# A change to a kernel

A Trainium2 kernel in raw Bass. Each change is traced through the code before it is run; then its result is given, and at the end why.

## The inputs

From the reference program:

~~~python
D_MODEL = 1024
BATCH = 1
SEQ = 512
DEPTH = 2
N_META = 16
BLOCK = 128
A_HEADS = 8
A_HEAD_DIM = 64
IDX_HEADS = 8
IDX_DIM = 64
TOPK_MAX = 256
N_BUCKETS = 32
MAX_DISTANCE = 128
B_HEADS = 4
B_QK_DIM = 128
B_V_DIM = 256
ROPE_BASE = 10000.0
C_HEADS = 16
C_HEAD_DIM = 64
D_FF = 2816
CONV_WIDTH = 3
EPS = 1e-6
A_Q = A_HEADS * A_HEAD_DIM
A_IQ = IDX_HEADS * IDX_DIM
B_QK = B_HEADS * B_QK_DIM
B_V = B_HEADS * B_V_DIM
EVEN_SPLITS = [A_Q, A_Q, A_Q, A_IQ, IDX_DIM, IDX_HEADS, B_QK, B_QK, B_V, B_V]
EVEN_IN = sum(EVEN_SPLITS)
EVEN_OUT = A_Q + B_V
C_W = C_HEADS * C_HEAD_DIM
ODD_IN = 3 * C_W
DEPTH_2 = 1
HEAD_DIM = 64
FOX_HEADS = 4
FOX_W = FOX_HEADS * HEAD_DIM
CONV_W = 256
CONV_K = 3
MLSTM_HEADS = 4
MLSTM_W = MLSTM_HEADS * HEAD_DIM
MLSTM_CHUNK = 64
SWA_Q_HEADS = 8
SWA_KV_HEADS = 2
SWA_W = SWA_Q_HEADS * HEAD_DIM
SWA_KV_W = SWA_KV_HEADS * HEAD_DIM
WINDOW = 128
Q_BLOCK = 128
REL_BUCKETS = 32
REL_MAX_DIST = 128
N_BRANCH = 4
IN_COLS = sum(SPLIT_SIZES)
def setup_inputs(seed=0):
    out = dict(first_inputs(seed))
    for name, value in second_inputs(seed + 1).items():
        if name != "x":
            out[name + "_2"] = value
    return out
def setup_inputs(seed=0):
    import zlib
    import numpy as np
    out = dict(_drawn_inputs(seed))
    spreads = {}
    factors = {'ffn_conv_b': 5.952,
     'fox_q_gain_2': 6.751,
     'fox_k_gain_2': 8.0,
     'mlstm_i_bias_2': 200.0,
     'mlstm_h_gain_2': 3.963,
     'swa_q_gain_2': 8.0,
     'swa_k_gain_2': 8.0,
     'swa_sinks_2': 171.665,
     'rel_bias_2': 2.968}
    for name, (base, spread) in spreads.items():
        noise = np.random.default_rng([zlib.crc32(name.encode()), seed]).standard_normal(out[name].shape)
        drawn = base * np.exp(spread * noise) if base else spread * noise
        out[name] = __import__('jax').numpy.asarray(drawn.astype(out[name].dtype))
    for name, factor in factors.items():
        out[name] = (out[name] * factor).astype(out[name].dtype)
    return out
~~~

## The kernel

This version passes the check below. Parts that the changes do not touch are left out, as marked.

~~~python
from contextlib import ExitStack, contextmanager
import numpy as np
import concourse.bass as bass
from concourse import mybir
F32 = mybir.dt.float32
F32R = mybir.dt.float32r
ALU = mybir.AluOpType
ACT = mybir.ActivationFunctionType
AX_X = mybir.AxisListType.X
P = 128
D = 1024
KB = D // P
META = 16
# ... lines 14 to 18 left out
T2 = SEQ
# ... lines 20 to 45 left out
        self.sem, self.made, self.read = sem, Count(), {}
    def by(self, ins, k=1):
        ins.then_inc(self.sem, k)
        self.made.step(k)
    def reader(self, who):
        return self.read.setdefault(who, Count())
    def take(self, eng, who, k=1):
        eng.wait_ge(self.sem, self.reader(who).step(k))
    def last(self, eng):
        eng.wait_ge(self.sem, self.made.value())
# ... lines 56 to 61 left out
def make_plan():
    plan, at = {}, 0
# ... lines 64 to 73 left out
    for l in range(3):
# ... lines 75 to 84 left out
        for c, (_, n) in enumerate(CHUNKS):
# ... lines 86 to 94 left out
    at = 0
# ... lines 96 to 103 left out
CONSTS = {"ident": (0, 128), "ones": (128, 128), "causal": (256, 512), "causalT": (768, 128)}
NCONST = 896
EXTRA = {}
def lay_extra():
# ... lines 108 to 114 stand in the diff
NEXTRA = lay_extra()
KEYTILE = [(s, min(P, T1 - P * s)) for s in range(5)]
PIECES = [(4, 512, 528), (3, 384, 528), (2, 256, 528), (1, 128, 528), (0, 264, 528), (0, 0, 264)]
TILE_AT = [0, 528, 928, 1200, 1344]
TRI = 1360
def program(nc, xT, w_all, params, consts, extra, sinks, relb1, relb2, scratch, out):
    ctx = ExitStack()
    with ctx:
        def sb(name, shape, dt=F32):
            return ctx.enter_context(nc.sbuf_tensor(name, shape, dt))
        def sem(name):
            return ctx.enter_context(nc.semaphore(name))
        def signal(name):
            return Signal(sem(name))
        ps = ctx.enter_context(nc.psum_tensor("ps", [P, 8, 512], F32))
# ... lines 130 to 145 left out
        with nc.sbuf_tensor("Yf", [P, 2 * YW], F32) as Yf:
# ... lines 147 to 153 left out
        ARENA = 17040
        with nc.sbuf_tensor("arena_r", [P, ARENA], F32R) as arena_r:
            pass
        arena = sb("arena", [P, ARENA])
        def param(name, c=0, rows=P):
            a = PARAMS[name][0] + c
            return par[0:rows, a:a + 1]
# ... lines 161 to 163 left out
        ident, ones, causal, causalT = (const(n) for n in ("ident", "ones", "causal", "causalT"))
        class Cut:
            def __init__(self, at=0, arena=arena):
                self.at, self.arena = at, arena
                self.end = 2 * YW if arena is Yf else ARENA
            def __call__(self, words, rows=P, **dims):
                v = self.arena[0:rows, self.at:self.at + words]
                self.at += words
# ... lines 172 to 187 left out
        y_ready = signal("y_ready")
        sq_made, sq_used, rms_sum, rms_std = (signal(n) for n in ("sq_made", "sq_used", "rms_sum", "rms_std"))
        n_hi = signal("n_hi")
# ... lines 191 to 196 stand in the diff
            "hn_sq", "hn_sum", "hn_std", "hn_done", "v_made", "v_copied", "tb_copied", "tb_lo", "idx_dup",
            "idx_dup_read", "p_scores", "p_lo", "p_logits", "p_exp", "p_scaled", "p_turned", "p_copied", "p_av",
            "p_hi", "row_log", "row_scan", "bc_made", "bc_copied", "m_w", "m_wd", "m_s", "m_a", "m_o", "m_ss",
            "m_std", "mg_sum", "mg_hi", "memset_done", "stage_dve", "o_used", "row_done", "gain_both", "rs_first",
# ... lines 201 to 207 stand in the diff
        block = ctx.enter_context(nc.Block())
        @contextmanager
        def loop(eng, trips, counts):
# ... lines 211 to 231 left out
        def pe_first(pe, units, T, before=None, both=False):
            js, ns = unit(*units[3])
            xh, xl = normed(T)
            for group in [(k, units[:3]) for k in range(KB)] + [(k, units[3:]) for k in range(KB)]:
# ... lines 236 to 238 left out
                for stage, b in group[1]:
# ... lines 240 to 246 left out
                    for part, (w, x) in enumerate(((wh, xh), (wh, xl), (wl, xh))):
                        for h, (c0, c1) in enumerate(spans(T, b)):
                            mm = pe.matmul(ps[:, 2 * j + h, 0:c1 - c0], w[:, j, k, :], moving(x, k, c0, c1),
                                           start=(k == 0 and part == 0), stop=(k == KB - 1 and part == 2))
# ... lines 251 to 261 left out
        def three_products(pe, bank, j, k, x, blk, first, last, T=T1):
            for part, (w, x_) in enumerate(((wh, x[0]), (wh, x[1]), (wl, x[0]))):
                for h, (c0, c1) in enumerate(halves(T)):
                    mm = pe.matmul(ps[:, bank + h, 0:c1 - c0], w[:, j, k, :], moving(x_, blk, c0, c1),
                                   start=(first and part == 0), stop=(last and part == 2))
            return mm
        def woven_group(pe, u, k, bank, before, x=None, last=KB - 1, T=T1):
# ... lines 269 to 275 left out
        def woven_evac(v, u, bank, dst, scale=1.0):
            v.wait_ge(unit_done[u % 4], u // 4 + 1)
            o, src, r = cols(dst, T1), ps[:, bank:bank + 2, 0:264], cols(rs_view(T1), T1)
# ... lines 279 to 287 left out
        def pe_units(pe, stage, T, src=None, blocks=tuple(range(KB)), groups=None, only=None, start=0, ready=None):
            sh, sl = src if src else normed(T)
            def body(i):
                for b in (range(stage.units) if only is None else only):
# ... lines 292 to 295 left out
                    gs = groups(b) if groups else [(0, (sh, sl), list(enumerate(blocks)))]
                    for bank, (sh_, sl_), ks in gs:
                        for at, (k, blk) in enumerate(ks):
                            if ready is not None and b == 0:
                                pe.wait_ge(y_ready.sem, ready + k + 1)
                            for part, (w, x) in enumerate(((wh, sh_), (wh, sl_), (wl, sh_))):
                                for h, (c0, c1) in enumerate(spans(T, b)):
                                    mm = pe.matmul(ps[:, 2 * j + h + bank, 0:c1 - c0], w[:, j, k, :],
                                                   moving(x, blk, c0, c1), start=(at == 0 and part == 0),
                                                   stop=(at == len(ks) - 1 and part == 2))
# ... lines 306 to 311 left out
        def rs_view(T):
            return Yf[:, KB * T1:KB * T1 + T] if T != T2 else arena[:, ARENA - T2:ARENA]
        def evac_units(v, stage, T, dst, scale=1.0, only=None):
            r = cols(rs_view(T), T)
            for b in (range(stage.units) if only is None else only):
                j, n = unit(stage, b)
                v.wait_ge(unit_done[j], n)
                o = cols(dst[:, b, :], T)
# ... lines 320 to 325 left out
        def evac_trip(v, stage, i, dst, n):
            for b in range(n):
                j, k = unit(stage, b, i)
                v.wait_ge(unit_done[j], k)
                v.tensor_tensor(dst[:, b], acc(j, T2), rs_view(T2), ALU.mult).then_inc(acc_free[j], 1)
        def split_hi(act, j, landed):
            act.wait_ge(raw_landed[j // 2], landed)
            act.activation(wh[:, j], raw[:, j // 2, :, P * (j % 2):P * (j % 2) + P], ACT.Copy).then_inc(hi_split, 1)
# ... lines 334 to 341 left out
        def evac_act(act, stage, T, dst, func, only=None):
            for b in (range(stage.units) if only is None else only):
# ... lines 344 to 346 left out
                sig["gate_act"].by(act.activation(dst[:, b, :], dst[:, b, :], func))
# ... lines 348 to 357 left out
        YBLK = {T: (lambda part, T=T: part[:, 0:(KB if T == T1 else 10) * T].rearrange("p (b t) -> p b t", t=T))
# ... lines 359 to 365 left out
        def rsqrt(act, done, dst, src, bias, scale):
            acts.by(act.activation(dst, src, ACT.Ln, bias=bias, scale=scale))
            acts.last(act)
            done.by(act.activation(dst, dst, ACT.Exp, scale=-0.5))
        def norm_pe(pe, T, j, both):
            views = norm_views(T, both)
            sq_used.take(pe, "pe", KB)
            for h, (c0, c1) in enumerate(halves(T)):
                mm = pe.matmul(ps[:, 2 * j + h, 0:c1 - c0], ones, views[1][:, c0:c1], start=True, stop=True)
            if both:
                mm = pe.matmul(ps[:, 2 * j + 1, :], ones, views[3], start=True, stop=True)
            rms_sum.by(mm)
        def norm_act(act, stage, T, off, gain, first, then=None, both=False):
# ... lines 379 to 381 left out
            for b in range(KB):
# ... lines 383 to 394 left out
                n_hi.by(act.activation(normed(T)[0][:, b], norm_cols(x, T), ACT.Copy, scale=param(gain, b)))
# ... lines 396 to 419 left out
        def norm_dve(v, stage, T, off, gain, first, both=False):
            views = norm_views(T, both)
            xh, xl = normed(T)
            for b in range(KB + 1):
                if b < KB and stage is not None:
                    residual_unit(v, stage, T, off, b // 4, b % 4)
                if b:
                    c = b - 1
                    n_hi.take(v, "dve")
                    h_ready.by(v.scalar_tensor_tensor(out=xl[:, c], in0=norm_cols(X[:, c, off:off + T], T),
                                                      scalar=param(gain, c), in1=xh[:, c].bitcast(F32),
                                                      op0=ALU.mult, op1=ALU.subtract))
# ... lines 432 to 458 left out
        def ffn_act(act, l):
# ... lines 460 to 462 left out
            for c, (m0, n) in enumerate(CHUNKS):
# ... lines 464 to 467 left out
                with loop(act, n // 2, counts) as i:
# ... lines 469 to 476 left out
                    for mm in range(2):
                        j, k = unit(st, 2 + mm, i)
                        act.wait_ge(acc_free[j], k)
                        sig["prod_hi"].by(act.activation(
                            YBLK[TU](Yh)[:, bass.ds(i * 2 + mm, 1), :].rearrange("p a n -> p (a n)"), t[:, mm],
                            ACT.Copy))
# ... lines 483 to 487 left out
        def ffn_dve(v, l, off):
# ... lines 489 to 493 left out
            for c, (m0, n) in enumerate(CHUNKS):
# ... lines 495 to 502 left out
                with loop(v, n // 2, counts) as i:
# ... lines 504 to 531 left out
                    for mm in range(2):
# ... lines 533 to 536 left out
                        y_ready.by(v.tensor_tensor(YBLK[TU](Yl)[:, yb, :].rearrange("p a n -> p (a n)"), t[:, mm],
                                                   YBLK[TU](Yh)[:, yb, :].rearrange("p a n -> p (a n)").bitcast(F32),
                                                   ALU.subtract))
# ... lines 540 to 542 left out
        def ffn_pe(pe, l):
            T, TU = FFN_T[l]
            pe_first(pe, [(PLAN[f"ffn{l}_up0"], b) for b in range(4)], T)
            for c, (m0, n) in enumerate(CHUNKS):
# ... lines 547 to 550 left out
        def turn_pe(pe, jobs, between=None, base=6, first=0):
            for n, (parts, _) in enumerate(jobs, first):
# ... lines 553 to 555 left out
                for src, col, *at in parts:
# ... lines 557 to 561 left out
        def flip_over(pe, dst, src, at=0):
            p, f = src.shape
            if f == P and p == P:
                return pe.transpose(dst, src, ident)
            return pe.matmul(dst, src, ident[at:at + p, at:at + p], start=True, stop=True)
# ... lines 567 to 571 left out
        def centred_copy(act, d, job, q, base):
            for rows, _, dst in job[1]:
                for hh in range(2):
                    src, x = ps[0:rows, base + q, 256 * hh:256 * hh + 256], dst[:, 256 * hh:256 * hh + 256]
# ... lines 576 to 651 left out
        def pairs_views(cut, tail, width=T1):
            L, PT = cut(4 * width, a=2, h=2), cut(2 * 640, h=2)
            D, small = tail(4 * P, a=2, h=2), tail(20)
# ... lines 655 to 797 left out
        def dsa_cases(d):
            cases = []
            for i, (q0, q1) in enumerate(QTILE):
                R, K = q1 - q0, P * i + META
                for b in range(4):
# ... lines 803 to 827 left out
                    rows = P if i else META
# ... lines 829 to 903 left out
        def dsa_act(act):
# ... lines 905 to 907 left out
            act.dma_start(d["cap"], extra[:, a:a + P]).then_inc(tables_landed.sem, 16)
# ... lines 909 to 931 left out
        def dsa_dve(v):
# ... lines 933 to 958 left out
            dst = [(d["vT"], 1.0), (d["q"], 64 ** -0.5), (d["k"], 1.0)]
            for tick in range(TICKS):
                if tick == 4:
                    tables_split(v, d["tables"]["hank"], *d["TBhl"])
                    v.wait_ge(tables_landed.sem, 16)
# ... lines 964 to 1123 left out
        def ret_first_pe(pe):
# ... lines 1125 to 1127 left out
            for n in range(4):
                for k in range(KB if n < 3 else 0):
                    woven_group(pe, u + n + 1, k, G0_BANK[n + 1], u + n - 1)
                if n == 0:
                    pe.wait_ge(tables_landed.sem, RET_TABLES[0])
# ... lines 1133 to 1136 left out
        def ret_pe(pe, g, fill):
# ... lines 1138 to 1156 left out
            if g:
                pe.wait_ge(tables_landed.sem, RET_TABLES[1])
# ... lines 1159 to 1205 left out
        def ret_first_act(act):
            d = ret_views()
            for name, dst, n in (("cos", d["cos"], T1), ("sin", d["sin"], T1), ("rot", d["rot"], P),
                                 ("decay", d["decay"].rearrange("p b t -> p (b t)"), 2 * T1)):
                a = EXTRA[name][0]
                act.dma_start(dst, extra[:, a:a + n]).then_inc(tables_landed.sem, 16)
            evac_act(act, PLAN["b_g0"], T1, d["G"], ACT.Silu)
        def ret_act(act, g, fill):
            d = ret_views()
            act.preload_act_table_set("natural_log_exp_and_others")
            if g:
                act.wait_ge(sig["ret_a"].sem, 12)
                a = EXTRA["decay"][0] + 2 * T1
                act.dma_start(d["decay"].rearrange("p b t -> p (b t)"), extra[:, a:a + 2 * T1])\
                   .then_inc(tables_landed.sem, 16)
# ... lines 1221 to 1267 left out
        def ret_lo(v, d, g, hh):
            for b in range(2):
                i = ret_block(g, 2 * hh + b)
                v.wait_ge(sig["ret_hi"].sem, 4 * g + 2 * hh + b + 1)
                sig["ret_lo"].by(v.tensor_tensor(YBLK[T1](Yl)[:, i], d["t"][:, b], YBLK[T1](Yh)[:, i].bitcast(F32),
                                                 ALU.subtract))
        def ret_first_dve(v):
            d = ret_views()
            for n in range(4):
                woven_evac(v, PLAN["b_g0"].first + n, G0_BANK[n], d["G"][:, n, :])
                if n == 0:
                    v.wait_ge(tables_landed.sem, RET_TABLES[0])
                rot_dve(v, d, 0, n, ROT_BANK[n])
        def ret_dve(v, g, fill):
# ... lines 1282 to 1289 left out
            if g:
                v.wait_ge(tables_landed.sem, RET_TABLES[1])
# ... lines 1292 to 1350 left out
        def stick_views():
# ... lines 1352 to 1360 left out
            return dict(V=V, start=start, vT=vT, keep=keep, rest=rest, AT=AT, AX=AX)
        def by_head(ap, x, at=0):
            w = STEP_WIDTH[x]
            return ap[:, at:at + 2 * w].rearrange("p (h n) -> p h n", h=2)
        def o_sums(rows, c0, c1):
            return ps[rows, A_BANK, 508 + c0:508 + c1] if c1 <= LEAD else ps[rows, A_BANK + 1, c0 - LEAD:c1 - LEAD]
# ... lines 1367 to 1403 left out
        def stick_turn(pe, d, m):
# ... lines 1405 to 1412 left out
            for slot, at in enumerate(STEP_SLOTS[x]):
# ... lines 1414 to 1416 left out
        def stick_av(pe, d, m):
# ... lines 1418 to 1421 left out
            for t, tiles in STEP_AV[x]:
                c0, c1 = (0, LEAD) if t < 0 else (LEAD + P * t, LEAD + P * t + P)
                for i, (s, slot) in enumerate(tiles):
# ... lines 1425 to 1477 left out
        def stick_act(act):
            d = stick_views()
            split_after(act, PLAN["c_v"], range(8))
            a, w = EXTRA["stickstart"]
            act.dma_start(d["start"], extra[:, a:a + w]).then_inc(tables_landed.sem, 16)
# ... lines 1483 to 1486 left out
            for n in range(STEPS + 2):
# ... lines 1488 to 1500 left out
                if x == 1 and n >= 4:
                    act.wait_ge(sig["o_used"].sem, n - 1)
                    sig["oT_hi"].by(act.activation(rest_cols(Yh, b - 1), o_sums(slice(0, P), LEAD, T3), ACT.Copy))
                if x == 2 and n < STEPS:
                    act.wait_ge(sig["o_used"].sem, n - 1)
                    sig["lead_hi"].by(act.activation(lead_cols(Yh, b), o_sums(slice(0, P), 0, LEAD), ACT.Copy))
                if 0 <= n - 1 < STEPS:
# ... lines 1508 to 1512 left out
                    if e:
                        act.activation(d["AX"][:, 0:e], ps[:, A_BANK, 0:e], ACT.Copy)
                    sig["a_copied"].by(act.activation(d["AT"], ps[:, bank:bank + 2, :], ACT.Copy))
# ... lines 1516 to 1522 left out
        def stick_dve(v):
# ... lines 1524 to 1530 left out
            for x, w in enumerate(STEP_WIDTH):
# ... lines 1532 to 1534 left out
            v.wait_ge(tables_landed.sem, 16 + 80 + 16)
            for n in range(STEPS + 2):
# ... lines 1537 to 1546 left out
                if x == 1 and n >= 4:
                    v.wait_ge(sig["oT_hi"].sem, b)
                    sig["oT_lo"].by(v.tensor_tensor(rest_cols(Yl, b - 1), o_sums(slice(0, P), LEAD, T3),
                                                    rest_cols(Yh, b - 1).bitcast(F32), ALU.subtract))
                if x == 2 and n < STEPS:
                    v.wait_ge(sig["lead_hi"].sem, b + 1)
                    sig["lead_lo"].by(v.tensor_tensor(lead_cols(Yl, b), o_sums(slice(0, P), 0, LEAD),
                                                      lead_cols(Yh, b).bitcast(F32), ALU.subtract))
# ... lines 1555 to 1557 left out
        WOVEN = PLAN["woven"].first
# ... lines 1559 to 1567 left out
        def fill_dve(v, u, k):
            if k == KB - 1:
                dst, scale = fill_outs()[u - WOVEN]
                v.wait_ge(unit_done[u % 4], u // 4 + 1)
                src = ps[:, fill_bank(u), :]
                if scale == 1.0:
                    ins = v.tensor_tensor(dst, src, rs_view(T2), ALU.mult)
                else:
                    ins = v.scalar_tensor_tensor(out=dst, in0=src, scalar=scale, in1=rs_view(T2), op0=ALU.mult,
                                                 op1=ALU.mult)
                ins.then_inc(acc_free[u % 4], 1)
        def fill_outs():
            d = b2_views()
            outs = [(d["mo"][:, b], 1.0) for b in range(2)] + [(d["sv"], 1.0)]
            outs += [(d["m_vT"][:, b], 1.0) for b in range(2)] + [(d["m_q"][:, b], 64 ** -0.5) for b in range(2)]
# ... lines 1583 to 1596 stand in the diff
            wide = lambda word0, n: at(word0, n * T2, a=n)
            blocks = lambda *places: [at(word0, T2) for word0 in places]
            return dict(
                consts, rows=at(0, T2, rows=68), M=at(512, T2, rows=4), u=at(1024, T2, rows=4),
                f_V=at(3072, 1024, t=4), NC=at(4096, 2048, h=4), f_L=at(6144, 2048, a=2, h=2),
                f_PT=at(8192, 1024, h=2), f_D=at(9216, 512, a=2, h=2), z=at(9728, T2, rows=68),
                l=at(10240, T2, rows=64), one=at(10752, T2, rows=64), f_sq=wide(6144, 2), f_rs=wide(7168, 2),
# ... lines 1604 to 1613 left out
                hi=Cut(2560, arena_r)(8 * T2, b=8), lo=Cut(6656, arena_r)(8 * T2, b=8))
# ... lines 1615 to 1618 left out
        def hn_sum(pe, n, sq, ring, bank):
# ... lines 1620 to 1622 left out
            sig["hn_sum"].by(pe.matmul(ps[:, bank + n % 2, :], b2_views()["blockones"], sq[:, n % ring], start=True,
# ... lines 1624 to 1630 left out
                  e / 64)
        def hn_apply(v, n, x, gain, rs, ring):
            v.wait_ge(sig["hn_std"].sem, hn_base[ring] + n + 1)
            sig["hn_done"].by(v.scalar_tensor_tensor(out=x, in0=x, scalar=gain, in1=rs[:, n % ring], op0=ALU.mult,
# ... lines 1635 to 1641 stand in the diff
        def fox_cases(d):
            cases = []
            for t in range(4):
                for b in range(2):
# ... lines 1646 to 1656 left out
                    cases.append(dict(
                        R=P, K=K, scores=scores, src=[ps[:, hh, 0:K] for hh in range(2)],
                        add=[d["NC"][:, 2 * b + hh, 0:K] for hh in range(2)], tiles=tiles,
                        copies=[(d["f_PT"][:, :, 0:K], ps[:, T_BANK:T_BANK + 2, 0:K])],
                        yh=YBLK[T2](Yh)[:, b, q0:q0 + P], yl=YBLK[T2](Yl)[:, b, q0:q0 + P], sink=None))
# ... lines 1662 to 1670 stand in the diff
        def fox_pe(pe, fill):
            d = b2_views()
            pe_first(pe, [(PLAN[n], b) for n in ("f_v", "f_q") for b in range(2)], T2, both=True)
            for n in ("f_k", "f_small"):
# ... lines 1675 to 1677 left out
            pe.wait_ge(tables_landed.sem, TB1 + 16 * len(CONSTS2) + 16)
            turn_pe(pe, v_jobs(d["f_vT"], d["f_V"], T2, 2), lambda n: fill(1))
            for n in range(4):
                hn_sum(pe, n, d["f_sq"], 2, 0)
                fill(2)
            sig["row_scan"].take(pe, "pe")
            sig["u_made"].by(pe.matmul(ps[0:4, 2, :], d["selu"], d["rows"], start=True, stop=True))
# ... lines 1685 to 1691 stand in the diff
            turned_all(pe, "pe")
            pairs_pe(pe, fox_cases(d), fox_pairs(d), DSA_STEPS, fox_fill(fill))
        def fox_act(act, fill):
            d = b2_views()
            for n in ("f_v", "f_q", "f_k"):
                split_after(act, PLAN[n], range(2))
# ... lines 1698 to 1704 stand in the diff
            act.activation(d["ident_r"], ident, ACT.Copy)
            act.activation(d["causal_r"], causal[:, 384:512], ACT.Copy)
            j, n = unit(PLAN["f_small"], 0)
            act.wait_ge(acc_free[j], n)
            split_hi(act, j, (n + 1) * 16)
            bias = par[64:68, PARAMS["rowbias"][0]:PARAMS["rowbias"][0] + 1]
            sig["row_bias"].by(act.activation(d["rows"][64:68], d["z"][64:68], ACT.Identity, bias=bias))
# ... lines 1712 to 1717 left out
            sig["row_log"].by(act.activation(d["l"], d["l"], ACT.Ln, bias=1.0))
            fill(8)
            turn_copy(act, "act", v_jobs(d["f_vT"], d["f_V"], T2, 2))
            items = fox_items(d)
# ... lines 1722 to 1739 stand in the diff
                if n == 6 and part:
                    sig["mo_den"].take(act, "act")
                    acts.by(act.activation(d["mo"], d["mo"], ACT.Ln))
# ... lines 1743 to 1745 left out
        def fox_dve(v, fill):
# ... lines 1747 to 1757 left out
            dve.by(v.scalar_tensor_tensor(out=d["l"], in0=d["z"][0:64], scalar=0.0, in1=d["l"], op0=ALU.min,
                                          op1=ALU.subtract))
            dve.last(v)
            sig["row_bias"].take(v, "dve")
            sig["row_scan"].by(v.tensor_tensor_scan(d["rows"][0:64], d["one"], d["l"], 0.0, ALU.mult, ALU.add))
# ... lines 1763 to 1775 stand in the diff
                if n == 4:
                    sig["mo_exp"].take(v, "dve")
                    sig["mo_den"].by(v.tensor_scalar(d["mo"], d["mo"], CAP, 1.0, ALU.min, ALU.add))
            pairs_dve(v, fox_cases(d), fox_pairs(d), DSA_STEPS, fox_fill(fill), between)
        MP = [(b, s) for b in range(2) for s in range(4)]
        def mlstm_turns(d):
            rows = [(d["u"][:, P * t:P * t + P], 4 * t) for t in range(4)]
            return [(rows, [(P, (0, 16), d["ue"])])] + v_jobs(d["m_vT"], d["m_V"], T2, 2)
# ... lines 1784 to 1792 left out
        def mlstm_av(pe, d, n):
# ... lines 1794 to 1797 left out
            for bank in (O_AT, O_AT + 1):
                for hh in range(2):
                    w = d["m_V"][:, s, P * b + 64 * hh:P * b + 64 * hh + 64] if bank == O_AT else ones[:, 0:64]
                    mm = pe.matmul(ps[64 * hh:64 * hh + 64, bank, P * s:T2], w, d["AT"][:, n % 2, hh, 0:T2 - P * s],
                                   start=(s == 0), stop=(s == 3), skip_group_check=True)
            sig["m_o"].by(mm)
        def mlstm_sum(pe, d, b):
            pe.wait_ge(sig["m_sq"].sem, b + 1)
            sig["m_ss"].by(pe.matmul(ps[:, O_AT + 1, :], d["blockones"], d["sq"], start=True, stop=True))
# ... lines 1807 to 1820 stand in the diff
            for n in range(9):
                if n < 8:
                    mlstm_z(pe, d, n)
                    fill(4)
# ... lines 1825 to 1834 left out
        def mlstm_w(act, d, n):
# ... lines 1836 to 1839 left out
            for hh in range(2):
                h = 2 * b + hh
                ins = act.activation(d["W"][:, n % 2, hh, 0:T2 - P * s], d["NC"][:, h, P * s:T2], ACT.Exp,
                                     bias=d["ue"][:, 4 * s + h:4 * s + h + 1])
# ... lines 1844 to 1854 left out
        def mlstm_hi(act, d, b):
            act.wait_ge(sig["m_y"].sem, b + 1)
            sig["m_hi"].by(act.activation(YBLK[T2](Yh)[:, 4 + b], d["h"], ACT.Copy))
        def swa_items(d):
            return d["s_q"] + [d["s_k"]]
        def mlstm_act(act, fill):
            d = b2_views()
            sig["bc_made"].take(act, "act")
            sig["bc_copied"].by(act.activation(d["NC"], ps[:, 0:4, :], ACT.Copy))
# ... lines 1864 to 1870 left out
            sig["sink_neg"].last(act)
# ... lines 1872 to 1920 left out
        def mlstm_lo(v, d, b):
            v.wait_ge(sig["m_hi"].sem, b + 1)
            sig["m_lo"].by(v.tensor_tensor(YBLK[T2](Yl)[:, 4 + b], d["h"], YBLK[T2](Yh)[:, 4 + b].bitcast(F32),
                                           ALU.subtract))
        def mlstm_dve(v, fill):
            d = b2_views()
            v.wait_ge(tables_landed.sem, TB1 + 16 * len(CONSTS2) + 16)
            sig["sink_neg"].by(v.tensor_scalar(d["sink"], d["sink"], -1.0, None, ALU.mult))
            sig["sink_neg"].last(v)
# ... lines 1930 to 1949 left out
        def swa_cases(d):
            cases = []
            for b in range(4):
                for t in range(4):
# ... lines 1954 to 1963 left out
                    cases.append(dict(
                        R=P, K=K, scores=scores, src=[ps[:, hh, 0:K] for hh in range(2)],
                        add=[d["TB"][:, b + 4 * hh, 0:K][:, ::-1] for hh in range(2)], tiles=tiles,
                        copies=[(d["s_PT"][:, :, 0:K], ps[:, T_BANK:T_BANK + 2, 0:K])], sink=[d["sink"][:, b + 4 * hh:b + 4 * hh + 1] for hh in range(2)],
                        yh=YBLK[T2](Yh)[:, 6 + b, q0:q0 + P], yl=YBLK[T2](Yl)[:, 6 + b, q0:q0 + P]))
            return cases
        def swa_pairs(d):
            return dict(L=d["s_L"], PT=d["s_PT"], D=d["s_D"], **pairs_small(d["small"]))
# ... lines 1972 to 1974 left out
        def swa_fill(fill, last=None):
            def work(n, part):
                if n < SWA_STEPS:
                    fill((3, 0)[part])
                elif last is not None and part and n < SWA_STEPS + 2:
# ... lines 1980 to 1993 left out
        def swa_act(act, fill):
# ... lines 1995 to 2004 left out
            def between(n, part):
                more(n, part)
                if n in (6, 11) and part:
                    b = n // 6 - (n == 6)
                    sig["cv_tmp"].take(act, "act")
                    sig["cv_hi"].by(act.activation(YBLK[T2](Yh)[:, 2 + b], d["cc"][:, b], ACT.Copy))
# ... lines 2011 to 2027 left out
        def conv_lo(v, d, b):
            sig["cv_hi"].take(v, "dve")
            lo = YBLK[T2](Yl)[:, 2 + b]
            sig["cv_lo"].by(v.tensor_tensor(lo, d["cc"][:, b], YBLK[T2](Yh)[:, 2 + b].bitcast(F32), ALU.subtract))
# ... lines 2032 to 2051 left out
        def merge_first(pe, i):
# ... lines 2053 to 2060 left out
            for at, (k, blk) in enumerate(ks):
# ... lines 2062 to 2086 left out
        def merge_act(act):
            d = b2_views()
            for i in range(4):
# ... lines 2090 to 2098 left out
                for mm in range(2):
                    sig["mg_sum"].take(act, "act")
                    sig["mg_hi"].by(act.activation(d["hi"][:, 2 * i + mm], d["MG"][:, mm], ACT.Copy))
        def merge_dve(v):
            d = b2_views()
            t, MG = d["t"], d["MG"]
            for i in range(4):
# ... lines 2106 to 2113 left out
                for mm in range(2):
                    for a, (b, bank) in enumerate(((mm, 0), (mm, 1), (2 + mm, 0), (2 + mm, 1))):
# ... lines 2116 to 2132 left out
                for mm in range(2):
                    sig["mg_hi"].take(v, "dve")
                    y_ready.by(v.tensor_tensor(d["lo"][:, 2 * i + mm], MG[:, mm], d["hi"][:, 2 * i + mm].bitcast(F32),
                                               ALU.subtract))
                y_ready.last(v)
        @block.sync
        def _(sp):
# ... lines 2140 to 2149 left out
            sp.dma_start(cst[:, :], consts).then_inc(cst_landed, 16)
# ... lines 2151 to 2166 left out
        def _(pool):
            pool.memset(eps[:, 0:1], EPS).then_inc(pool_zero, 1)
            pool.memset(eps[:, 1:2], 64 * EPS).then_inc(pool_zero, 1)
            def split_lo(i):
                for j in range(4):
                    pool.wait_ge(hi_split, i * 4 + (j + 1))
                    pool.tensor_tensor(wl[:, j], raw[:, j // 2, :, P * (j % 2):P * (j % 2) + P],
                                       wh[:, j].bitcast(F32), ALU.subtract).then_inc(split_ready[j], 1)
# ... lines 2175 to 2247 left out
def bucket(n):
# ... lines 2249 to 2251 left out
    return np.where(n < 16, n, np.minimum(large, 31))
def const_arrays():
    c = np.zeros((P, NCONST), np.float32)
    e = np.zeros((P, NEXTRA), np.float32)
    p, f = np.arange(P)[:, None], np.arange(P)[None, :]
    def put(a, table, name, v):
        at = table[name][0]
        a[:v.shape[0], at:at + v.shape[1]] = v
    put(c, CONSTS, "ident", (p == f).astype(np.float32))
    put(c, CONSTS, "ones", np.ones((P, P), np.float32))
    put(c, CONSTS, "causal", np.concatenate([np.zeros((P, 384)), np.where(f > p, NEG, 0.0)], 1))
    put(c, CONSTS, "causalT", np.where(p > f, NEG, 0.0))
    put(e, EXTRA, "cap", np.where(f <= p, CAP, -CAP))
    put(e, EXTRA, "blockones", (p // 64 == f // 64).astype(np.float32))
    begin = np.where(np.arange(T1)[None, :] == P - p, 1.0, 0.0)
    lead = np.where(np.arange(META)[None, :] == np.maximum(LEAD - p, 0), 1.0, 0.0)
    put(e, EXTRA, "stickstart", np.concatenate([begin, lead], 1))
    put(e, EXTRA, "rot", np.where(p == f + 64, -1.0, 0.0) + np.where(p + 64 == f, 1.0, 0.0))
    half = 64
    inv = (1.0 / (np.float32(10000.0) ** (np.arange(half, dtype=np.float32) / half))).astype(np.float32)
    ang = (np.arange(T1, dtype=np.float32)[:, None] * inv[None, :]).astype(np.float64).T
    put(e, EXTRA, "cos", np.concatenate([np.cos(ang)] * 2, 0))
    put(e, EXTRA, "sin", np.concatenate([np.sin(ang)] * 2, 0))
    diff = np.arange(T1)[None, :] - p
# ... lines 2276 to 2286 stand in the diff
    b = np.arange(32)[:, None]
    hot = (bucket(dist)[None, :] == b) & (np.arange(384) < 383)[None, :]
    back = np.append(np.arange(382, -1, -1), 383)
    put(e, EXTRA, "onehot1", (hot.astype(np.float32) - (b == 31))[:, back])
    valid = ((dist >= 0) & (dist < 128))[None, :]
    put(e, EXTRA, "onehot2", np.concatenate([hot & valid, ~valid], 0).astype(np.float32)[:, back])
    return c, e
def lay_weights(a):
    wide = np.zeros((UNITS, P, KB, P), np.float32)
    at = [0]
    def put(cols_):
        k = -(-cols_.shape[0] // P)
        wide[at[0], :, 0:k, 0:cols_.shape[1]] = cols_.reshape(k, P, cols_.shape[1]).transpose(1, 0, 2)
        at[0] += 1
    def many(w, c0, n):
        for m in range(n):
            put(w[:, c0 + P * m:c0 + P * m + P])
# ... lines 2304 to 2312 left out
    put(w[:, 2048:2120])
# ... lines 2314 to 2327 left out
    small = np.zeros((D, 68), np.float32)
    small[:, 0:4], small[:, 32:36], small[:, 64:68] = w[:, 768:772], w[:, 2312:2316], w[:, 2308:2312]
    put(small)
    many(w, 2316, 2), many(w, 3212, 1), many(w, 2052, 2), many(w, 1540, 2), many(w, 1796, 2)
    order = np.concatenate([np.arange(64) + 64 * h for b in range(4) for h in (b, b + 4)])
    many(w[:, 2572:3084][:, order], 0, 4), many(w, 3084, 1)
    many(w, 772, 2), many(w, 1284, 2), many(w, 1028, 2)
    first = np.concatenate([a["w_fox_out_2"][0], a["w_conv_out_2"][0]], 0)
    second = np.concatenate([a["w_mlstm_out_2"][0], a["w_swa_out_2"][0][order]], 0)
# ... lines 2337 to 2345 left out
def lay_small(a):
    par = np.zeros((P, NPARAM), np.float32)
    def put(name, v):
        at = PARAMS[name][0]
        par[:v.shape[0], at:at + v.shape[1]] = v
    blocks = lambda v: v.reshape(-1, P).T
    put("g_mix0", blocks(a["norm_mix"][0])), put("g_mix1", blocks(a["norm_mix"][1]))
    put("g_ffn0", blocks(a["norm_ffn"][0])), put("g_ffn1", blocks(a["norm_ffn"][1]))
    put("g_final", blocks(a["norm_final"])), put("g_attn", blocks(a["attn_norm_2"][0]))
    put("g_ffn2", blocks(a["ffn_norm_2"][0])), put("gn", blocks(a["even_gn_gain"][0]))
    for l in range(2):
        w = np.concatenate([a["ffn_conv_w"][l], a["ffn_conv_b"][l][None]], 0)
        put(f"conv{l}", w.reshape(4, FB, P).transpose(2, 1, 0).reshape(P, 4 * FB))
    put("conv2", a["conv_w_2"][0].reshape(3, 2, P).transpose(2, 1, 0).reshape(P, 6))
    for name, src in (("fq", "fox_q_gain_2"), ("fk", "fox_k_gain_2"), ("sq", "swa_q_gain_2"), ("sk", "swa_k_gain_2")):
        put(name, np.concatenate([a[src][0]] * 2)[:, None])
    put("mh", blocks(a["mlstm_h_gain_2"][0]))
    rows = np.zeros((68, 1), np.float32)
    rows[0:4, 0], rows[32:36, 0], rows[64:68, 0] = a["fox_f_bias_2"][0], a["mlstm_f_bias_2"][0], a["mlstm_i_bias_2"][0]
    put("rowbias", rows)
    return par
def kernel(**inputs):
# ... lines 2368 to 2370 left out
    consts, extra = const_arrays()
    arrays = {
        "xT": np.ascontiguousarray(np.concatenate([a["meta_tokens"], a["x"][0]], 0).T),
        "w_all": lay_weights(a), "params": lay_small(a), "consts": consts, "extra": extra,
# ... lines 2375 to 2382 left out
    program(nc, h["xT"], h["w_all"], h["params"], h["consts"], h["extra"], h["sinks"], h["relb1"], h["relb2"], scratch,
# ... lines 2384 to 2386 left out
~~~

## The check

Each version is built for the chip and then run in the instruction-level simulator with its race detector on. The run must end, and the outputs must be finite and agree with the reference within bounds. A version can fail by a data race, a semaphore race, a deadlock, NaN or inf, wrong values, a read of memory that it has not written, or a refusal by the build. The simulator fills memory that was never written with NaN and refuses most reads of bytes that still belong to an earlier tile.

## Change 1, to the kernel above

~~~diff
--- before.py
+++ after.py
@@ -108,7 +108,7 @@
     at = 0
     for name, cols in (("cap", 128), ("blockones", 128), ("stickstart", 544), ("rot", 128),
                        ("cos", 528), ("sin", 528), ("decay", 4 * 528), ("selneg", 512), ("onehot1", 384),
-                       ("onehot2", 384), ("sele1", 256), ("sele2", 256), ("selu", 4)):
+                       ("onehot2", 384), ("sele", 256), ("selu", 4)):
         EXTRA[name] = (at, cols)
         at += cols
     return at
@@ -191,6 +191,7 @@
         tables_landed = signal("tables_landed")
         out_stored = sem("out_stored")
         b_landed, v_written = sem("b_landed"), sem("v_written")
+        parts_packed = sem("parts_packed")
         sig = {n: signal(n) for n in (
             "g_conv", "g_silu", "prod_hi", "cv_tmp", "cv_hi", "cv_lo", "idx", "idx_relu", "idx_added", "z_made",
             "e_made", "oT_hi", "oT_lo", "rot_made", "rot_done", "ret_s", "ret_a", "ret_o", "ret_var", "ret_std",
@@ -201,7 +202,7 @@
             "rs_mean", "rs_second", "gate_act", "row_bias", "out_gate", "u_made", "u_read", "mo_exp", "m_sq",
             "e_read", "m_h", "m_hi", "m_y", "m_lo", "ret_t", "ret_sum", "ret_sq", "ret_hi", "ret_y", "ret_lo",
             "mo_den", "mo_done", "m_den", "m_rd", "a_made", "lead_lo", "a_turned", "a_copied", "s_made", "lead_hi",
-            "sink_neg")}
+            "sink_neg", "sel_made", "part_hi", "part_rest", "part_mid", "part_lo")}
         turn_done = [signal(f"turn_done{q}") for q in range(2)]
         turn_out = [signal(f"turn_out{q}") for q in range(2)]
         turn_count = {}
@@ -1583,14 +1584,42 @@
             outs += [(d["m_k"][:, b], 1.0) for b in range(2)] + [(q, 1.0) for q in d["s_q"]] + [(d["s_k"], 1.0)]
             outs += [(d[n][:, b], 1.0) for n in ("cu", "cc", "cb") for b in range(2)]
             return outs + [(g, 1.0) for g in d["G"]]
+        PART_AT = 32
+        def part_hi(act, d, x, rows):
+            sig["part_hi"].by(act.activation(d["part_hi_r"][0:rows], x, ACT.Copy))
+        def part_rest(v, d, x, rows):
+            sig["part_hi"].take(v, "dve")
+            sig["part_rest"].by(v.tensor_tensor(d["part_rest"][0:rows], x, d["part_hi_r"][0:rows].bitcast(F32),
+                                                ALU.subtract))
+        def part_mid(act, d, rows):
+            sig["part_rest"].take(act, "act")
+            sig["part_mid"].by(act.activation(d["part_mid_r"][0:rows], d["part_rest"][0:rows], ACT.Copy))
+        def part_lo(v, d, rows):
+            sig["part_mid"].take(v, "dve")
+            sig["part_lo"].by(v.tensor_tensor(d["part_lo_r"][0:rows], d["part_rest"][0:rows],
+                                              d["part_mid_r"][0:rows].bitcast(F32), ALU.subtract))
+        def part_pack(act, d, dst, at, row):
+            for n, name in enumerate(("part_hi_r", "part_mid_r", "part_lo_r")):
+                act.dma_start(dst[at + 4 * n:at + 4 * n + 4].bitcast(F32),
+                              d[name][row:row + 4].bitcast(F32)).then_inc(parts_packed, 16)
         def b2_views():
             def at(word0, words, rows=P, where=arena, **dims):
                 return Cut(word0, where)(words, rows=rows, **dims)
+            def parts(word0, words, n, where=arena):
+                return where[PART_AT:PART_AT + n, word0:word0 + words]
             def y(part, blk, n, **dims):
                 return at(part * YW + blk * T2, n * T2, where=Yf, **dims)
             c = Cut(1536)
-            consts = dict(blockones=c(P), selneg=c(4 * P, rows=4, h=4), sele1=c(256, rows=68), sele2=c(256, rows=4),
-                          selu=c(4, rows=68), small=c(20), sink=c(8), ue=c(16))
+            consts = dict(blockones=c(P), selu=c(4, rows=68), small=c(20), sink=c(8), ue=c(16))
+            neg, e = c.at, c.at + 4 * P
+            c.at += 4 * P + 256
+            consts.update(selneg=parts(neg, 4 * P, 12), selneg_r=parts(neg, 4 * P, 12, arena_r), sele=parts(e, 256, 24),
+                          sele_r=parts(e, 256, 24, arena_r))
+            for name, word0, n in (("f_parts", 512, 12), ("m_parts", 1024, 24)):
+                consts[name + "_r"] = parts(word0, T2, n, arena_r)
+            for name, word0 in (("part_hi", 9216), ("part_mid", 15872), ("part_lo", 10240)):
+                consts[name + "_r"] = at(word0, T2, where=arena_r)
+            consts["part_rest"] = at(9728, T2)
             r = Cut(c.at, arena_r)
             consts.update(ident_r=r(P), causal_r=r(P))
             assert r.at <= 3072
@@ -1635,7 +1664,7 @@
                                                      op1=ALU.mult))
         hn_base = {2: 0, 1: 4}
         TB1 = 16 + 80 + 16
-        CONSTS2 = ("blockones", "selneg", "sele1", "sele2", "selu")
+        CONSTS2 = ("blockones", "selneg", "sele", "selu")
         DSA_STEPS, FOX_STEPS, SWA_STEPS = 20, 8, 16
         def fox_items(d):
             return [d["f_q"][:, 0], d["f_q"][:, 1], d["f_k"][:, 0], d["f_k"][:, 1]]
@@ -1662,9 +1691,9 @@
             return cases
         def fox_pairs(d):
             return dict(L=d["f_L"], PT=d["f_PT"], D=d["f_D"], **pairs_small(d["small"]))
-        def spread_pe(pe, selneg, row):
+        def spread_pe(pe, d, parts):
             for h in range(4):
-                mm = pe.matmul(ps[:, h, :], selneg[:, h, :], row, start=True, stop=True)
+                mm = pe.matmul(ps[:, h, :], d["selneg_r"][:, P * h:P * h + P], parts, start=True, stop=True)
             sig["bc_made"].by(mm)
         def fox_fill(fill):
             return lambda n, part: fill((5, 0)[part] if n < FOX_STEPS else (0, 3 - (n == FOX_STEPS + 2))[part])
@@ -1685,7 +1714,9 @@
             fill(4)
             pe.wait_ge(sig["hn_std"].sem, 4)
             sig["u_read"].take(pe, "pe")
-            spread_pe(pe, d["selneg"], d["rows"][0:4])
+            pe.wait_ge(parts_packed, 6 * 16)
+            sig["sel_made"].take(pe, "pe")
+            spread_pe(pe, d, d["f_parts_r"])
             fill(8)
             sig["bc_copied"].take(pe, "pe")
             pe.wait_ge(sig["hn_done"].sem, 4)
@@ -1698,7 +1729,6 @@
             for name in CONSTS2:
                 a, n = EXTRA[name]
                 dst = d[name]
-                dst = dst.rearrange("p h c -> p (h c)") if name == "selneg" else dst
                 act.dma_start(dst, extra[0:dst.shape[0], a:a + n]).then_inc(tables_landed.sem, 16)
             act.dma_start(d["sink"], bass.AP(tensor=sinks.tensor, offset=0, ap=[[0, P], [1, 8]]))\
                .then_inc(tables_landed.sem, 16)
@@ -1722,18 +1752,39 @@
             for n in range(5):
                 if n < 4:
                     hn_square(act, n, items[n], d["f_sq"], 2)
+                if n == 1:
+                    sig["row_scan"].take(act, "act")
+                    part_hi(act, d, d["rows"], 68)
+                if n == 2:
+                    part_mid(act, d, 68)
                 if n:
                     hn_root(act, n - 1, d["f_rs"], 2, 0, n <= 2)
+                if n == 3:
+                    sig["part_lo"].take(act, "act")
+                    part_pack(act, d, d["f_parts_r"], 0, 0)
+                    part_pack(act, d, d["m_parts_r"], 12, 32)
+                    act.wait_ge(tables_landed.sem, TB1 + 16 * len(CONSTS2) + 16)
+                    for name in ("selneg", "sele"):
+                        ins = act.activation(d[name + "_r"], d[name], ACT.Copy)
+                    sig["sel_made"].by(ins)
+                if n:
                     fill(2)
             fill(4)
             sig["u_made"].take(act, "act")
             sig["u_read"].by(act.activation(d["u"], ps[0:4, 2, :], ACT.Copy))
             sig["bc_made"].take(act, "act")
             sig["bc_copied"].by(act.activation(d["NC"], ps[:, 0:4, :], ACT.Copy))
+            sig["row_done"].take(act, "act")
+            act.wait_ge(parts_packed, 6 * 16)
+            part_hi(act, d, d["M"], 4)
             fill(12)
+            part_mid(act, d, 4)
             more = fox_fill(fill)
             def between(n, part):
                 more(n, part)
+                if n == 1 and part:
+                    sig["part_lo"].take(act, "act")
+                    part_pack(act, d, d["m_parts_r"], 0, 0)
                 if n == 2 and part:
                     act.wait_ge(acc_free[(WOVEN + 1) % 4], (WOVEN + 1) // 4 + 1)
                     sig["mo_exp"].by(act.activation(d["mo"], d["mo"], ACT.Exp, scale=-1.0))
@@ -1763,13 +1814,22 @@
             items = fox_items(d)
             for n in range(4):
                 hn_apply(v, n, items[n], param("fq" if n < 2 else "fk"), d["f_rs"], 2)
+                if n == 0:
+                    sig["row_scan"].last(v)
+                    part_rest(v, d, d["rows"], 68)
+                if n == 1:
+                    part_lo(v, d, 68)
                 fill(2)
             fill(4)
             v.wait_ge(sig["u_read"].sem, 1)
             sig["row_done"].by(v.tensor_tensor_scan(d["M"], d["one"][0:4], d["u"], 0.0, ALU.mult, ALU.max))
             fill(12)
+            sig["row_done"].last(v)
+            part_rest(v, d, d["M"], 4)
             sig["bc_copied"].take(v, "dve")
             def between(n):
+                if n == 0:
+                    part_lo(v, d, 4)
                 x = X[:, n, META:META + T2]
                 sig["stage_dve"].by(v.scalar_tensor_tensor(out=x, in0=x, scalar=param("g_final", n), in1=first_rs(),
                                                            op0=ALU.mult, op1=ALU.mult))
@@ -1807,14 +1867,13 @@
         def mlstm_pe(pe, fill):
             d = b2_views()
             pe.wait_ge(sig["p_lo"].sem, DSA_STEPS + FOX_STEPS)
-            sig["row_done"].take(pe, "pe")
-            spread_pe(pe, d["selneg"], d["M"])
+            pe.wait_ge(parts_packed, 9 * 16)
+            spread_pe(pe, d, d["m_parts_r"][0:12])
             turn_pe(pe, mlstm_turns(d), lambda n: fill(1))
             fill(3)
             sig["bc_copied"].take(pe, "pe")
             for b in range(2):
-                pe.matmul(ps[:, 2 + b, :], d["sele1"][:, P * b:P * b + P], d["rows"], start=True, stop=False)
-                mm = pe.matmul(ps[:, 2 + b, :], d["sele2"][:, P * b:P * b + P], d["M"], start=False, stop=True)
+                mm = pe.matmul(ps[:, 2 + b, :], d["sele_r"][:, P * b:P * b + P], d["m_parts_r"], start=True, stop=True)
             sig["e_made"].by(mm)
             fill(8)
             turned_all(pe, "pe")
@@ -2276,11 +2335,11 @@
     decay = [np.where(diff >= 0, np.exp(np.maximum(diff, 0) * np.log(1.0 - 2.0 ** (-5.0 - h))), 0.0) * P ** -0.5
              for h in range(4)]
     put(e, EXTRA, "decay", np.concatenate(decay, 1))
-    put(e, EXTRA, "selneg", np.concatenate([np.where(np.arange(4)[:, None] == h, -1.0, 0.0) * np.ones((4, P))
+    part = np.arange(24)[:, None]
+    put(e, EXTRA, "selneg", np.concatenate([np.where(part[0:12] % 4 == h, -1.0, 0.0) * np.ones((12, P))
                                             for h in range(4)], 1))
     row, pair = np.arange(68)[:, None], np.concatenate([np.arange(P) // 64, np.arange(P) // 64 + 2])[None, :]
-    put(e, EXTRA, "sele1", np.where(row == 32 + pair, -1.0, 0.0))
-    put(e, EXTRA, "sele2", np.where(row[0:4] == pair, -1.0, 0.0))
+    put(e, EXTRA, "sele", np.where(part % 4 == pair, -1.0, 0.0))
     put(e, EXTRA, "selu", np.where(row == 64 + np.arange(4)[None, :], 1.0, np.where(row == 32 + np.arange(4)[None, :],
                                                                                     -1.0, 0.0)))
     dist = 255 - np.arange(384)
~~~

### Trace

1. The hunks, in order.
- `lay_extra`: `sele1`/`sele2` become one `sele` of 256 columns.
- A new semaphore `parts_packed` and five new signals, `sel_made` and the `part_*` signals.
- New helpers `part_hi`, `part_rest`, `part_mid`, `part_lo` and `part_pack`.
- `b2_views`: constants move, with views at partition 32. Scratch goes at words 9216 (hi), 15872 (mid), 10240 (lo) and 9728 (rest).
- `CONSTS2` drops to four names. `spread_pe` takes float32r parts into banks 0 to 3.
- `fox_pe`, `fox_act` and `fox_dve`: the split of `rows`, then of `M`.
- `mlstm_pe`: waits for 144 and uses one matmul per `b` into banks 2 and 3.
- Host: `selneg` is 12 rows, `sele` 24 rows.

2. Constant layout. `Cut(1536)` gives blockones 1536–1664, selu to 1668, small to 1688, sink to 1696, ue to 1712. Then neg is 1712–2224, e is 2224–2480, ident_r 2480–2608, causal_r 2608–2736. The assertion against 3072 holds. Nothing overlaps within this list.

3. Are the operands legal? `selneg_r` is partitions 32–43 and `f_parts_r` is partitions 32–43. `sele_r` and `m_parts_r` are 32–55. The row tile starts at 32, which the Trainium skill's TensorE page allows for both operands, and K of 12 or 24 stays inside one quadrant. Output widths are 512 fp32, one bank. The vector subtracts have all operands starting at partition 0. Legal.

4. Who writes the constants before use? The DMA loop fills `selneg` and `sele` with 12 and 24 rows. ACT waits for `TB1 + 16*4 + 16`, which matches four constants plus the sink, then copies both in place to float32r and raises `sel_made`. PE takes it. Closed.

5. The values. The hi, mid, lo rows repeat every four, so `part % 4 == h` adds the three pieces of row h with -1. For `sele`, rows 0–11 hold M and 12–23 hold rows 32–35 of `rows`. Both get -1, as `sele1` and `sele2` did. The arithmetic agrees.

6. First split, `rows`. ACT at n=1 takes `row_scan` and writes hi. DVE after `hn_apply` 0 waits for `part_hi` and writes rest over `z`. The scan input `l` was already formed from `z`, and DVE has taken `row_bias`. ACT at n=2 writes mid, and DVE after `hn_apply` 1 writes lo over `l`, whose reader, the scan, was awaited by `row_scan.last`. At n=3 ACT takes `part_lo` and issues 3 + 3 DMAs, to 96. All 68 rows are written by the scan (0–63) and the bias activation (64–67).

7. Could that split deadlock? DVE's `part_rest` follows `hn_apply` 0, which needs root 0, made at ACT n=1. `part_mid` at ACT n=2 is issued before root 1, and `part_lo` on DVE follows `hn_apply` 1, needing root 1, also made at n=2. ACT asks for `part_lo` at n=3 only. No cycle in the printed lines.

8. Does a wait of `parts_packed` mix increments? PE waits for 96 with six DMAs issued. The seventh is issued after ACT itself waited for 96. The full multiple is required, as the skill's DMA page demands. The last wait, 144, is all nine. Sound.

9. Second split, `M`: reuse of the scratch. ACT waits for 96 before overwriting hi, so the earlier DMA reads are finished. ACT `part_mid` follows its take of the first `part_lo`. DVE's new rest follows its take of `part_mid`; its new lo follows ACT's `part_mid`, which follows the 96. These overwrites are ordered.

10. Placement of M's hi piece over time. `part_hi_r` is `at(9216, T2, where=arena_r)`, words 9216–9727. The same function has `f_D=at(9216, 512, a=2, h=2)`, words 9216–9727 of `arena`, the same bytes. `fox_pairs` hands `D=d["f_D"]` to the pair routine. ACT writes hi for M before `fill(12)`, before the pairs begin, and reads it last by DMA in `between` at `n == 1 and part`: `part_pack(act, d, d["m_parts_r"], 0, 0)`. So hi must survive pair steps 0 and 1, where `D` is in use.

11. Is `D` clobbered or raced there? `D` has `a=2, h=2` blocks of 128: slot 0 is 9216–9471, slot 1 is 9472–9727, presumably alternating by step as a two-slot buffer. All fox cases have `R=P`, so partitions 0–3 are included. Steps 0 and 1 would fill both slots, and steps 2 to 7 again. The pair code is left out, so whether it writes `D`, and its engine and exact tick, cannot be named. If a write comes before the pack, hi of M is lost. If it comes after, it must wait for the DMA's read.

12. Which line would order such a write after the DMA? `parts_packed` is waited on by PE in `fox_pe` (96), by ACT (96) and by PE in `mlstm_pe` (144, after all fox pairs). No printed wait in `fox_dve` or in ACT's `between` reaches for 97 or more. An issue on the ACT queue is not completion: the DMA page says only the completion semaphore says the data has moved. Later `D` writes in steps 2 to 7 are thus unordered with the read of 9216–9727 by the packing DMA. This suspicion stays open.

13. Do the other pieces share this fault? Rest at 9728 and lo at 10240 lie beyond `f_D`, in dead `z` and `l`. `L` is 6144–8191 and `PT` 8192–9215, so neither touches them. Mid at 15872–16383 ends before `rs_view` at 16528. Other views there are in omitted lines. `f_parts` and `m_parts` at partitions 32+ miss `M` and `u`, which use partitions 0–3.

14. Destination of the M pack: partitions 32–43 of words 1024–1535. PE reads them after 144. Closed.

15. Weighing. The split arithmetic, constants and semaphore counts hold. The fault is the aliasing of `part_hi_r` with the live `f_D` across pair steps 0 and 1, with the DMA read unordered against the pair routine's writes. Overwriting could also give wrong sums, but the race detector should meet the unordered DMA read first. The remaining doubt is whether and where the unseen code writes `D`.

Verdict before the run: it fails with a data race (chance of passing: 22 in 100).

### Result

The version passed the check. It also gave the right result on a Trainium2 chip.

## Why change 1 passed

A near version read memory that it had not written, or went out of bounds:

~~~text
RuntimeError: Attempt to read data for sbuf tensor arena (id: 19) accessed memory that's potentially conflicting with
  - arena_r (line 155, 
~~~

From that version to this one:

~~~diff
--- before.py
+++ after.py
@@ -1600,6 +1600,7 @@
                                               d["part_mid_r"][0:rows].bitcast(F32), ALU.subtract))
         def part_pack(act, d, dst, at, row):
-            for n, name in enumerate(("part_hi", "part_mid", "part_lo")):
-                act.dma_start(dst[at + 4 * n:at + 4 * n + 4], d[name][row:row + 4]).then_inc(parts_packed, 16)
+            for n, name in enumerate(("part_hi_r", "part_mid_r", "part_lo_r")):
+                act.dma_start(dst[at + 4 * n:at + 4 * n + 4].bitcast(F32),
+                              d[name][row:row + 4].bitcast(F32)).then_inc(parts_packed, 16)
         def b2_views():
             def at(word0, words, rows=P, where=arena, **dims):
@@ -1616,7 +1617,7 @@
                           sele_r=parts(e, 256, 24, arena_r))
             for name, word0, n in (("f_parts", 512, 12), ("m_parts", 1024, 24)):
-                consts[name], consts[name + "_r"] = parts(word0, T2, n), parts(word0, T2, n, arena_r)
+                consts[name + "_r"] = parts(word0, T2, n, arena_r)
             for name, word0 in (("part_hi", 9216), ("part_mid", 15872), ("part_lo", 10240)):
-                consts[name], consts[name + "_r"] = at(word0, T2), at(word0, T2, where=arena_r)
+                consts[name + "_r"] = at(word0, T2, where=arena_r)
             consts["part_rest"] = at(9728, T2)
             r = Cut(c.at, arena_r)
@@ -1761,6 +1762,6 @@
                 if n == 3:
                     sig["part_lo"].take(act, "act")
-                    part_pack(act, d, d["f_parts"], 0, 0)
-                    part_pack(act, d, d["m_parts"], 12, 32)
+                    part_pack(act, d, d["f_parts_r"], 0, 0)
+                    part_pack(act, d, d["m_parts_r"], 12, 32)
                     act.wait_ge(tables_landed.sem, TB1 + 16 * len(CONSTS2) + 16)
                     for name in ("selneg", "sele"):
@@ -1784,5 +1785,5 @@
                 if n == 1 and part:
                     sig["part_lo"].take(act, "act")
-                    part_pack(act, d, d["m_parts"], 0, 0)
+                    part_pack(act, d, d["m_parts_r"], 0, 0)
                 if n == 2 and part:
                     act.wait_ge(acc_free[(WOVEN + 1) % 4], (WOVEN + 1) // 4 + 1)
~~~

The easiest place to break is the copy that gathers the split rows. `arena_r` is closed at once (`pass`) and `arena` is allocated after it, so both names cover the same bytes. `part_hi`, `part_mid` and `part_lo` write through `arena_r`. `part_pack` also reads `("part_hi_r", "part_mid_r", "part_lo_r")` and writes `f_parts_r` and `m_parts_r`, and PE reads those under `arena_r`.

The near version read `d["part_hi"]`, an `arena` view, after ACT had written `d["part_hi_r"]`. The message, a read of `arena` conflicting with `arena_r`, fits this; the first `part_pack` is likely the access. Its destination had the mirror fault: written as `arena`, read by PE as `arena_r` (not run alone). The deciding rule, that bytes are read under the name that last wrote them, comes from the message and the check.

`.bitcast(F32)` on both sides keeps the DMA a plain copy. The Trainium skill's DMA page says a float32r destination always casts and that casts need the GpSimd queue; these DMAs are issued from ACT.

`selneg` and `sele` land in `arena`, and ACT rewrites them in place through `arena_r` before `sel_made`. Waits at 96 and 144 equal six and nine DMAs.

What keeps `f_D` clear of the last pack is not printed; only the clean run speaks for it.

The trace in hindsight. Steps 10 to 12 produced the forecast. They correctly found that `part_hi_r` and `f_D` share words 9216–9727, then took "where `D` is in use" for granted in pair steps 0 and 1, with "presumably alternating" slots. The printed code shows only that `D` is handed over, not whether, when or by whom it is written. Step 12 went from no printed wait to "thus unordered", although the pair routine, where such a wait could stand, is left out. Step 15 then ranked this unproved overlap as the first fault; the race detector reported nothing in the run.

No step asked under which name `part_pack` reads. Step 6 only counted "3 + 3 DMAs", and step 14 closed the destination on the wait for 144 alone. The `_r` names in `part_pack` beside the two allocations would have shown that the names match. Step 4 noted the in-place rewrite but tied it to no ownership rule. Step 3 checked the matmul and the subtracts but not the DMA, whose `.bitcast(F32)` on both sides makes it legal on the ACT queue.

To carry over. When a change adds DMAs between views of memory that two tensor names share, check that each read uses the name that last wrote the bytes, and that a float32r copy on the ACT queue is bitcast on both sides. Count an alias as a race only once the other access is established and no wait, drain or barrier is found to order the two.
